# Rebalancing Vector and Scalar work around the MLP start: one operand-form unit per weight split, and the second-norm modulation columns moved inside the last output-projection pair

A Trainium2 kernel in raw Bass, reviewed for correctness before it was run.

## The reference

~~~python
import math
import jax, jax.numpy as jnp
from jax import lax
import numpy as np
D_MODEL = 2048
BATCH = 1
SEQ = 512
DEPTH = 1
GRID_W = 64
HEAD_DIM = 128
MIX_WIDTH = D_MODEL
NA_WIDTH = MIX_WIDTH // 2
DA_WIDTH = MIX_WIDTH - NA_WIDTH
NA_HEADS = NA_WIDTH // HEAD_DIM
DA_HEADS = DA_WIDTH // HEAD_DIM
DA_QK_DIM = HEAD_DIM // 2
NA_WIN_ROWS_MAX = 8
NA_WIN_COLS = 16
T5_BUCKETS = 32
T5_MAX_DIST = 128
D_FF = -(-8 * D_MODEL // (3 * 256)) * 256
Q_BLOCK = 128
EPS = 1e-6
PROJ_WIDTH = 3 * NA_WIDTH + 2 * DA_HEADS * 2 * DA_QK_DIM + DA_WIDTH
kernel_name = "hybrid_na_diffattn_adaln_block"
def rms_norm(x, g):
    xf = x.astype(jnp.float32)
    y = xf * lax.rsqrt(jnp.mean(xf * xf, axis=-1, keepdims=True) + EPS)
    return (y * g.astype(jnp.float32)).astype(x.dtype)
def neighbourhood_attention(q, k, v, rpb):
    B, S, H, dh = q.shape
    rows = S // GRID_W
    kr = min(NA_WIN_ROWS_MAX, rows)
    kc = NA_WIN_COLS
    qg = q.reshape(B, rows, GRID_W, H, dh)
    kg = k.reshape(B, rows, GRID_W, H, dh)
    vg = v.reshape(B, rows, GRID_W, H, dh)
    r = jnp.arange(rows)
    row_start = jnp.clip(r - kr // 2, 0, rows - kr)
    key_rows = row_start[:, None] + jnp.arange(kr)[None, :]
    k_band = kg[:, key_rows]
    v_band = vg[:, key_rows]
    cidx = jnp.arange(GRID_W)
    col_start = jnp.clip(cidx - kc // 2, 0, GRID_W - kc)
    in_win = (cidx[None, :] >= col_start[:, None]) & (cidx[None, :] < col_start[:, None] + kc)
    rel_r = key_rows - r[:, None] + NA_WIN_ROWS_MAX - 1
    rel_c = jnp.clip(cidx[None, :] - cidx[:, None], -(kc - 1), kc - 1) + NA_WIN_COLS - 1
    bias = rpb.astype(jnp.float32)[:, rel_r[:, None, :, None], rel_c[None, :, None, :]]
    s = jnp.einsum('brqhd,brjkhd->bhrqjk', qg, k_band).astype(jnp.float32) * (dh ** -0.5)
    s = s + bias[None]
    s = jnp.where(in_win[:, None, :], s, -jnp.inf)
    p = jax.nn.softmax(s.reshape(B, H, rows, GRID_W, kr * GRID_W), axis=-1)
    p = p.reshape(B, H, rows, GRID_W, kr, GRID_W).astype(v.dtype)
    o = jnp.einsum('bhrqjk,brjkhd->brqhd', p, v_band)
    return o.reshape(B, S, H * dh)
def t5_bucket(rel):
    nb = T5_BUCKETS // 2
    ret = jnp.where(rel > 0, nb, 0)
    n = jnp.abs(rel)
    max_exact = nb // 2
    nf = jnp.maximum(n, 1).astype(jnp.float32)
    large = max_exact + (jnp.log(nf / max_exact) / math.log(T5_MAX_DIST / max_exact)
                         * (nb - max_exact)).astype(jnp.int32)
    large = jnp.minimum(large, nb - 1)
    return ret + jnp.where(n < max_exact, n, large)
def differential_attention(q, k, v, t5_table, lam):
    B, S, H, _, dq = q.shape
    nblk = S // Q_BLOCK
    kpos = jnp.arange(S)
    q_blocks = jnp.moveaxis(q.reshape(B, nblk, Q_BLOCK, H, 2, dq), 1, 0)
    starts = jnp.arange(nblk) * Q_BLOCK
    table = t5_table.astype(jnp.float32)
    scale = dq ** -0.5
    def block_fn(args):
        qb, start = args
        qpos = start + jnp.arange(Q_BLOCK)
        bias = jnp.transpose(table[t5_bucket(kpos[None, :] - qpos[:, None])], (2, 0, 1))
        s = jnp.einsum('bqhmd,bkhmd->bhmqk', qb, k).astype(jnp.float32) * scale
        s = s + bias[None, :, None]
        p = jax.nn.softmax(s, axis=-1)
        a = (p[:, :, 0] - lam * p[:, :, 1]).astype(v.dtype)
        return jnp.einsum('bhqk,bkhd->bqhd', a, v)
    o = lax.map(block_fn, (q_blocks, starts))
    return jnp.moveaxis(o, 0, 1).reshape(B, S, H, v.shape[-1])
def setup_inputs(seed: int = 0) -> dict:
    key = jax.random.key(seed)
    ks = jax.random.split(key, 20)
    f32 = jnp.float32
    D = D_MODEL
    nrm = lambda k, shape, s: jax.random.normal(k, shape, f32) * s
    return {
        "x": nrm(ks[0], (BATCH, SEQ, D), 1.0),
        "c": nrm(ks[1], (BATCH, D), 1.0),
        "w_ada": nrm(ks[2], (DEPTH, D, 6 * D), 0.5 * D ** -0.5),
        "b_ada": nrm(ks[3], (DEPTH, 6 * D), 0.01),
        "norm1_g": 1.0 + nrm(ks[4], (DEPTH, D), 0.02),
        "w_in": nrm(ks[5], (DEPTH, D, PROJ_WIDTH), D ** -0.5),
        "na_rpb": nrm(ks[6], (DEPTH, NA_HEADS, 2 * NA_WIN_ROWS_MAX - 1, 2 * NA_WIN_COLS - 1), 0.5),
        "na_out_g": 1.0 + nrm(ks[7], (DEPTH, NA_WIDTH), 0.02),
        "da_lambda": nrm(ks[8], (DEPTH, 4, DA_QK_DIM), 0.1),
        "da_subln_g": 1.0 + nrm(ks[9], (DEPTH, HEAD_DIM), 0.02),
        "t5_table": nrm(ks[10], (T5_BUCKETS, DA_HEADS), 0.5),
        "w_out": nrm(ks[11], (DEPTH, MIX_WIDTH, D), MIX_WIDTH ** -0.5),
        "norm2_g": 1.0 + nrm(ks[12], (DEPTH, D), 0.02),
        "w_gate": nrm(ks[13], (DEPTH, D, D_FF), D ** -0.5),
        "w_up": nrm(ks[14], (DEPTH, D, D_FF), D ** -0.5),
        "w_down": nrm(ks[15], (DEPTH, D_FF, D), D_FF ** -0.5),
        "final_g": 1.0 + nrm(ks[16], (D,), 0.02),
    }
def reference(x, c, w_ada, b_ada, norm1_g, w_in, na_rpb, na_out_g, da_lambda, da_subln_g,
              t5_table, w_out, norm2_g, w_gate, w_up, w_down, final_g):
    B, S, D = x.shape
    cs = jax.nn.silu(c)
    o1 = NA_WIDTH
    o2 = o1 + NA_WIDTH
    o3 = o2 + NA_WIDTH
    o4 = o3 + DA_HEADS * 2 * DA_QK_DIM
    o5 = o4 + DA_HEADS * 2 * DA_QK_DIM
    for layer in range(DEPTH):
        mod = cs @ w_ada[layer] + b_ada[layer]
        sh1, sc1, g1, sh2, sc2, g2 = jnp.split(mod, 6, axis=-1)
        h = rms_norm(x, norm1_g[layer]) * (1 + sc1[:, None]) + sh1[:, None]
        proj = h @ w_in[layer]
        na_q = proj[..., :o1].reshape(B, S, NA_HEADS, HEAD_DIM)
        na_k = proj[..., o1:o2].reshape(B, S, NA_HEADS, HEAD_DIM)
        na_v = proj[..., o2:o3].reshape(B, S, NA_HEADS, HEAD_DIM)
        da_q = proj[..., o3:o4].reshape(B, S, DA_HEADS, 2, DA_QK_DIM)
        da_k = proj[..., o4:o5].reshape(B, S, DA_HEADS, 2, DA_QK_DIM)
        da_v = proj[..., o5:].reshape(B, S, DA_HEADS, HEAD_DIM)
        na_o = rms_norm(neighbourhood_attention(na_q, na_k, na_v, na_rpb[layer]), na_out_g[layer])
        lam_init = 0.8 - 0.6 * math.exp(-0.3 * layer)
        lp = da_lambda[layer].astype(jnp.float32)
        lam = jnp.exp(jnp.sum(lp[0] * lp[1])) - jnp.exp(jnp.sum(lp[2] * lp[3])) + lam_init
        da_o = differential_attention(da_q, da_k, da_v, t5_table, lam)
        da_o = (rms_norm(da_o, da_subln_g[layer]) * (1.0 - lam_init)).reshape(B, S, DA_WIDTH)
        mix = jnp.concatenate([na_o, da_o], axis=-1) @ w_out[layer]
        x = x + g1[:, None] * mix
        h2 = rms_norm(x, norm2_g[layer]) * (1 + sc2[:, None]) + sh2[:, None]
        ff = (jax.nn.silu(h2 @ w_gate[layer]) * (h2 @ w_up[layer])) @ w_down[layer]
        x = x + g2[:, None] * ff
    return rms_norm(x, final_g)
_drawn_inputs = setup_inputs
def setup_inputs(seed=0):
    import zlib
    import numpy as np
    out = dict(_drawn_inputs(seed))
    spreads = {}
    factors = {'b_ada': 3.978,
     'norm1_g': 8.0,
     'na_out_g': 8.0,
     'da_lambda': 5.745,
     'da_subln_g': 8.0,
     't5_table': 2.825,
     'norm2_g': 8.0,
     'final_g': 2.906}
    for name, (base, spread) in spreads.items():
        noise = np.random.default_rng([zlib.crc32(name.encode()), seed]).standard_normal(out[name].shape)
        drawn = base * np.exp(spread * noise) if base else spread * noise
        out[name] = __import__('jax').numpy.asarray(drawn.astype(out[name].dtype))
    for name, factor in factors.items():
        out[name] = (out[name] * factor).astype(out[name].dtype)
    return out
~~~

## The kernel before

This version passed the check below.

Parts that the change does not touch are left out, as marked.

~~~python
import math
from contextlib import ExitStack
import numpy as np
import concourse.bass as bass
from concourse import mybir
from concourse.alu_op_type import AluOpType as ALU
F32 = mybir.dt.float32
F32R = mybir.dt.float32r
ACT = mybir.ActivationFunctionType
AX = mybir.AxisListType
P = 128
D = 2048
S = 512
KT = D // P
QB = S // P
NH = 16
NAH = 8
GW = 64
WIN = 16
RR, RC = 15, 31
GR = S // GW
TC = GW // QB
SUB = 8
SW = SUB * GR
NSUB = GW // SUB
NA_FROM = (5, 3, 1, 0)
NA_WIDTH = (3, 4, 4, 3)
NA_SKIP = (0, 0, 0, SW)
FF = 5632
FT = FF // P
CH = 4
FC = FT // CH
HALF = KT // 2
NB = 5
H2_ORDER = tuple(range(NB, KT)) + tuple(range(NB))
MAKES = {(1, 3): (0,), (2, 1): (1, 2), (2, 2): (3,), (2, 3): (4, 5), (3, 1): (6,), (3, 2): (7,)}
PW = HALF * P
PH = 7
HS = S // 2
NPL = 4
FS = FT - NPL
NF = 7
PLAIN0 = (0, FT - 2 * PH)
ST0 = 2 * PH
UPDATES = 3
EPS = 1e-6
LAM_INIT = 0.8 - 0.6 * math.exp(-0.3 * 0)
BIG = 1e30
LAG = 1
BW = 2 * (NAH - 1) * GW
RAW_A, RAW_B = 6, 4
FIRST = 2
KA, KB = 8, 7
ROWS = (2, 1, 1, 1, 2, 1, 2, 1, 2, 1, 1, 1, 0, 0)
OUT_AFTER = {1: (0, 1, 2), 2: (3, 4, 5), 3: (6, 7, 8), 5: (9,), 7: (10,), 9: (11,), 11: (12,), 13: (13,)}
NORM_AFTER = {10: (0,), 12: (1, 2), 13: (3,)}
WARM = 10
NK = KA + KB
# ... lines 59 to 61 left out
AO = 8
ADA = {"na4": (6, -6), "da4": (4, 48 - 4 * (NAH + 1))}
ADA_O = 72
MIX_POOL = 8
# ... lines 66 to 68 left out
SHIFT = 4 * HALF
SD0 = DOWN0 + SHIFT
PD2 = SD0 + NF * HALF
PCOLS = PH * P
ORDER = ((0, 0), (0, 1), (1, 0), (1, 1))
BY_HALF = ((1, 0), (1, 1), (0, 0), (0, 1))
BY_TILE = ((0, 0), (1, 0), (0, 1), (1, 1))
RAW_OF = {(0, 0): 0, (0, 1): 2, (1, 0): 3, (1, 1): 1}
GRP0 = NH + KT // 2
PAD = 64
SPLIT_NO = {"A11": 0, "A22": 2, "S3": 3, "S2": 4, "S1": 5, "A12": 6, "S4": 8}
FORM_SLOT = {"A11": 0, "A22": 1, "S2": 0, "S3": 3, "S1": 4, "A12": 1, "S4": 3}
FIRST_SLOT = {"A11": 0, "A22": 4, "A12": 3, "S3": 1, "S2": 0, "S1": 4, "S4": 4}
FIRST_NO = {"A22": -1, "A12": 0, "A11": 3, "S3": 4, "S2": 5, "S1": 6, "S4": 8}
FORM_RAW = {"A11": 0, "A22": 3, "S2": 3, "S3": 0, "S1": 2, "A12": 1, "S4": 1}
# ... lines 84 to 88 left out
def layer(nc, x, c, w_ada, b_ada, norm1_g, w_first, w_in, rpb, na_g, lam_p, sub_g, t5, w_out, norm2_g, w_gu, w_down,
          final_g, out):
    ctx = ExitStack()
    with ctx:
        def sb(name, cols, dt=F32, parts=P):
            return ctx.enter_context(nc.sbuf_tensor(name, [parts, cols], dt))
        def sem(name):
            return ctx.enter_context(nc.semaphore(name))
        def bank(name):
            return ctx.enter_context(nc.psum_tensor(name, [P, S], F32))
        h_at = (nc.sbuf_base + 31) // 32 * 32
        H = sb("H", 2 * KT * S, F32R)
        H_hi, H_lo = H[:, 0:KT * S], H[:, KT * S:2 * KT * S]
        x_at = (nc.sbuf_base + 31) // 32 * 32
        X = sb("X", KT * S)
# ... lines 104 to 116 left out
        modp = sb("modp", 6 * KT * 2)
        mod = sb("mod", 6 * KT)
        st = sb("st", 8)
        bT = sb("bT", 6 * KT)
        gn1, gn2, gfin = sb("gn1", KT), sb("gn2", KT), sb("gfin", KT)
        gna, gsub = sb("gna", NAH), sb("gsub", 1)
        s1, s2 = sb("s1", KT), sb("s2", KT)
        eps, root_warm = sb("eps", 1), sb("root_warm", 1)
        lams = sb("lams", 4 * 64)
        ldot, lexp, nlam = sb("ldot", 2), sb("lexp", 2), sb("nlam", 1)
        rs, rr = sb("rs", 8), sb("rr", 8)
        shift_parts, shift_sum = sb("shift_parts", 2 * NB, F32R), sb("shift_sum", 16)
        nmax = sb("nmax", 8)
        LINE = 128
# ... lines 131 to 137 left out
        TW = HALF * HS
# ... lines 139 to 156 left out
        PT = [[split_att[:, S * (2 * i + w):S * (2 * i + w + 1)] for w in range(2)] for i in range(2)]
# ... lines 158 to 172 left out
        rpb_d = nc.dram_tensor("rpb_d", [2 * PAD + NAH * RR * RC], F32, kind="Internal")
        t5_d = nc.dram_tensor("t5_d", [NAH, 1024], F32, kind="Internal")
        f_d = nc.dram_tensor("f_d", [FT, P, S], F32, kind="Internal")
        keys_d = nc.dram_tensor("keys_d", [NK, P, S], F32, kind="Internal")
        PS = ctx.enter_context(nc.psum_tensor("PS", [P, 2 * S], F32))
# ... lines 178 to 187 left out
        first_in = [sem(f"first_in{i}") for i in range(8)]
        first_dot, ada_dot, kept = sem("first_dot"), sem("ada_dot"), sem("kept")
        mod_in = [sem(f"mod_in{i}") for i in range(4)]
        keys_in = [sem(f"keys_in{i}") for i in range(4)]
# ... lines 192 to 202 left out
        sq_made, sq_summed = sem("sq_made"), sem("sq_summed")
        mod_ready, h_hi, h_ready = sem("mod_ready"), sem("h_hi"), sem("h_ready")
        lam_dot, lam_exp, lam_ready = sem("lam_dot"), sem("lam_exp"), sem("lam_ready")
        log_made, root_made = sem("log_made"), sem("root_made")
# ... lines 207 to 260 left out
        LAND = {"T2": T2, "T3": T3, "T4": T4, "H": (H_hi, H_lo, H_f), "T1": T1}
        IN_H = (("H", 4), ("H", 5), ("H", 6), ("H", 7))
        EARLY = (("T4", 0), ("T4", 1), ("T4", 2), ("T4", 3), ("T2", 0), ("T2", 1), ("T2", 2), ("T2", 3)) + IN_H\
            + (("T3", 0), ("T3", 1))
        LATE = tuple(("H", k) for k in (8, 9, 10, 11, 12, 13, 14, 0, 4, 5, 6, 7, 1, 2))
        LAST = (("T2", 0), ("T2", 1), ("T2", 2), ("T2", 3), ("T3", 0), ("T3", 1), ("T3", 2), ("T3", 3)) + IN_H\
            + (("T1", 0), ("T1", 1))
        HOMES = {"early": EARLY, "late": LATE, "last": LAST}
        ENDING = [(i, h, b) for h in (1, 0) for i in (HALF - 2, HALF - 1) for b in range(2)]
        def ending_no(n):
            return SD0 - 7 + n + 2 * (n >= 6)
        MOVED = tuple(j for j in range(2 * PH) if EARLY[j] != LATE[j])
# ... lines 273 to 275 left out
        RUNS = [("early", 0, 4), ("early", 4, 8), ("early", 8, 12), ("early", 12, 14),
# ... lines 277 to 317 left out
        T_DONE = 6 * HALF
        DONE = KT - 2
        BATCHES = (((0, 7), (7, DONE), (DONE, KT)), ((DONE, KT), (0, 2), (2, 5), (5, 9), (9, DONE)))
# ... lines 321 to 340 left out
        KEY_SLOTS = (0, 1, 4, 5)
        LATE_SLOTS = (2, 3, 0, 1)
# ... lines 343 to 353 left out
        PAIR_SRC = (0, 2, 1, 3)
        PAIR_MIX = [(0, 0), (0, 1), (1, 0), (1, 1)] + PAIR1[4:]
# ... lines 356 to 636 left out
        def _(pe):
# ... lines 638 to 866 left out
            for k in range(NB):
                if k == 2:
                    token_sum(1)
                for b in range(2):
# ... lines 871 to 874 left out
                    tile(Sb[b], w_parts(2 * b), k, H_hi, H_lo, k, k == 0, k == NB - 1)
            pe.wait_ge(mod_ready, 7)
            for k in range(NB):
                pair_k = shift_parts[:, 2 * k:2 * k + 2]
# ... lines 879 to 892 left out
            for f in range(1, NPL):
                for g in range(2):
                    if f > 1:
                        pe.wait_ge(f_made if g else gated, f)
                    for h in range(2):
                        n = 4 * f + (MLP0 + 2 * g + h)
                        if f + g > 1:
                            piece(n, h, Pb[g], H_hi, H_lo, half_kts(h), KT - 1)
                            continue
                        ks = list(half_kts(1)) if h == 0 else list(range(NB, HALF)) + list(range(NB))
                        pe.wait_ge(lo_done, n + 1)
                        for k in ks:
                            if k < NB:
                                pe.wait_ge(mlp_ready, NB + KT - NB + k + 1)
                            mm = tile(Pb[g], w_parts(h), k % HALF, H_hi, H_lo, k, k == HALF, k == NB - 1)
                        mm.then_inc(used, 1)
            def column(src, k0, c0, step):
# ... lines 910 to 971 left out
            OM = (Ob, Mb)
# ... lines 973 to 1054 left out
        def _(act):
# ... lines 1056 to 1204 left out
            def load_small():
                for dst, src in ((gsub, sub_g), (gn2, norm2_g), (gfin, final_g), (gna, na_g)):
                    act.dma_start(dst[:, :], src).then_inc(par_in, 16)
                act.dma_start(lams[:, :], lam_p.partition_broadcast(P)).then_inc(par_in, 16)
# ... lines 1209 to 1247 left out
            def shift_high(k):
                act.wait_ge(xn_made, k // 4 + 1)
                act.activation(H_hi[:, k * S:k * S + S], X[:, k * S:k * S + S], ACT.Identity, bias=mod[:, k:k + 1])\
                    .then_inc(shift_hi, 1)
            keep_raw(0)
# ... lines 1253 to 1314 left out
            split_out(KT // 2, 1, 2, 0)
            act.wait_ge(mod_ready, 5)
            act.wait_ge(used, MLP0 - 1)
            for k in range(NB):
                act.activation(H_hi[:, k * S:k * S + S], X[:, k * S:k * S + S], ACT.Identity, scale=s2[:, k:k + 1])\
                    .then_inc(h2_hi, 1)
            token_root(3)
            def h2_high(i):
                k = H2_ORDER[i]
                act.wait_ge(t_made, i + 1)
                act.activation(H_hi[:, k * S:k * S + S], E0[i % 4], ACT.Identity, bias=mod[:, 3 * KT + k:3 * KT + k + 1])\
                    .then_inc(h2_hi, 1)
            def split_gu(f, j, slot_free=2):
                split(MLP0 + 4 * f + j, j % 2, j, landings(j, f + GRP0), slot_free=slot_free)
            def t_high_half(u):
                for i, t in enumerate((T1, T3, T2, T4)):
                    act.wait_ge(t_step, 6 * u + 3 + i)
# ... lines 1332 to 1339 left out
            h2_high(0)
            h2_high(1)
            act.wait_ge(first_dot, AO * (KT // 2 - 2) + 5)
            split_out(KT // 2, 3, 3, 0)
            for i in range(2, 9):
                h2_high(i)
            split_gu(1, 0, 4)
            for i in range(9, KT - NB):
                h2_high(i)
            split_gu(1, 1)
            act.wait_ge(mod_ready, 12)
            act.activation(gate, E1[0], ACT.Silu, bias=shift_sum[:, 0:1]).then_inc(gated, 1)
            for i in range(KT - NB, KT - 2):
                h2_high(i)
            split_gu(1, 2)
            act.wait_ge(used, MLP0 + 2)
            for i in range(KT - 2, KT):
                h2_high(i)
            for f in range(1, NPL):
                for j in range(3 if f == 1 else 1, 4):
                    split_gu(f, j)
                    for u in MAKES.get((f, j), ()):
                        t_high_half(u)
                act.wait_ge(used, MLP0 + 4 * f + 2)
                act.wait_ge(f_made, f)
                act.activation(gate, Pb[0][:, :], ACT.Silu).then_inc(gated, 1)
                if f < NPL - 1:
                    split_gu(f + 1, 0)
                else:
                    split_loaded(NPL, "A11", STR0 - 1)
            split_loaded(NPL, "A22", STR0)
            def keep_p1(f, first):
                act.wait_ge(used, form_no(f, 1))
                if not first:
                    act.wait_ge(c12_made, 2 * f - (2 * NPL + 1))
                act.activation(p1s, Pb[0][:, 0:S], ACT.Copy).then_inc(p1_kept, 1)
            def keep_11(f):
                act.wait_ge(used, form_no(f, 6))
                act.wait_ge(f_made, f)
                act.activation(gate_a, Pb[0][:, HS:S], ACT.Copy).then_inc(b_kept, 1)
            def silu(f):
                act.wait_ge(c11_made, nth(f))
                act.wait_ge(c12_made, 2 * f - (2 * NPL - 2))
                act.activation(gate, gate, ACT.Silu).then_inc(silu_made, 1)
            def product_set(f, first=False, last=False):
                split_form(f, "S3", summed, 4 * f + (1 - 4 * NPL), form_no(f, 0))
                split_form(f, "S2", summed, 4 * f + (3 - 4 * NPL), form_no(f, 1))
                split_form(f, "S1", summed, 4 * f + (2 - 4 * NPL), form_no(f, 0))
                keep_p1(f, first)
                split_loaded(f, "A12", form_no(f, 2))
# ... lines 1390 to 1540 left out
        def _(dve):
# ... lines 1542 to 1548 left out
            def dot(wt, acc, count_sem):
                half = acc % 2
                dve.tensor_tensor_reduce(wt, wt, csb[:, half * 1024:half * 1024 + 1024], 1.0, 0.0, ALU.mult, ALU.add,
                                         st[:, acc:acc + 1]).then_inc(count_sem, 1)
            def ada(p, form, v):
                u, _ = ada_of(p, form)
                if v == 0:
                    dve.wait_ge(kept, p)
                dve.wait_ge(ada_in[v % 2], 8 * u + 16 * (v // 2 + 1))
                dot(adar[:, (v % 2) * 1024:(v % 2) * 1024 + 1024], v, ada_dot)
# ... lines 1559 to 1582 left out
            def normalise(a, kind, q):
                t0 = score_no(a, kind)
                if kind == "na":
# ... lines 1586 to 1589 left out
                    e = na_scores(q)
                    dve.tensor_scalar(e, e, rr[:, q:q + 1], None, ALU.mult).then_inc(probs, 1)
                    return
                dve.wait_ge(exped, t0 + (2 * q + 2))
# ... lines 1594 to 1596 left out
                l0 = 8 * a - 8 * NAH
                dve.tensor_scalar(rr[:, 2 * q + 1:2 * q + 2], rr[:, 2 * q + 1:2 * q + 2], nlam[:, 0:1], None, ALU.mult)\
                    .then_inc(lam_part, 1)
                dve.wait_ge(lam_part, l0 + (2 * q + 1))
                dve.tensor_scalar(E1[q % 2], E1[q % 2], rr[:, 2 * q + 1:2 * q + 2], None, ALU.mult)\
                    .then_inc(lam_part, 1)
                dve.wait_ge(lam_part, l0 + (2 * q + 2))
                dve.scalar_tensor_tensor(E0[q], E0[q], rr[:, 2 * q:2 * q + 1], E1[q % 2], ALU.mult, ALU.add)\
                    .then_inc(probs, 1)
            def take_v(a):
# ... lines 1607 to 1616 left out
            def q_low(a, bank, kind):
# ... lines 1618 to 1620 left out
                else:
                    lo, q, hi = blocks(q_lo[:, :]), backwards(bank[:, :]), blocks(q_hi.bitcast(F32))
                dve.scalar_tensor_tensor(lo, q, -q_scale(kind), hi, ALU.mult, ALU.subtract).then_inc(q_out, 1)
            def k_low(a, src):
                dve.wait_ge(k_high, a + 1)
                dve.tensor_tensor(k_lo[:, :], src, k_hi.bitcast(F32), ALU.subtract).then_inc(k_out, 1)
            def take_o(a, kind):
# ... lines 1628 to 1633 left out
                dve.wait_ge(o_rstd, a - (NAH - 1))
                dve.scalar_tensor_tensor(dst, backwards(Ob[:, :]), gsub[:, 0:1], backwards(rstd[:, :]), ALU.mult, ALU.mult)\
                    .then_inc(o_out, 1)
            def token_rstd(n, between=None):
# ... lines 1638 to 1645 left out
            def keep(p, form):
                u, each = ada_of(p, form)
                dve.wait_ge(ada_dot, u + each)
                dve.tensor_copy(modp[:, bass.ds(u + 64, each)], st[:, 0:each]).then_inc(kept, 1)
            def na_step4(p, a, pkind, begin=False):
                if begin:
# ... lines 1652 to 1738 left out
            def na_scale(ks):
                for k in ks:
                    xk = X[:, k * S:k * S + S]
                    dve.scalar_tensor_tensor(xk, xk, gna[:, k:k + 1], sqacc[:, :], ALU.mult, ALU.mult)\
                        .then_inc(na_scaled, 1)
            def add_mod(lo, hi, done):
                halves = modp[:, 2 * lo:2 * hi].rearrange("p (n h) -> p n h", h=2)
                dve.tensor_tensor(mod[:, lo:hi], halves[:, :, 0], halves[:, :, 1], ALU.add).then_inc(mod_ready, 1)
                dve.wait_ge(mod_ready, done + 1)
                dve.tensor_tensor(mod[:, lo:hi], mod[:, lo:hi], bT[:, lo:hi], ALU.add).then_inc(mod_ready, 1)
                dve.wait_ge(mod_ready, done + 2)
            dve.memset(ones[:, :], 1.0).then_inc(const_ready, 1)
            dve.memset(nmax[:, :], 0.0).then_inc(const_ready, 1)
            dve.memset(eps[:, :], EPS).then_inc(const_ready, 1)
            dve.wait_ge(par_in, 16 * 2)
            dve.tensor_scalar(mod[:, KT:2 * KT], bT[:, KT:2 * KT], 1.0, None, ALU.add).then_inc(b1_ready, 1)
            dve.wait_ge(b1_ready, 1)
            dve.wait_ge(cs_ready, 1)
            def mod_row(i):
                dve.wait_ge(mod_in[i % 4], 16 * (i // 4 + 1))
                col = KT + i if i < KT else i - KT
                dve.tensor_tensor_reduce(mod_rows[i % 4], mod_rows[i % 4], csb[:, :], 1.0, 0.0, ALU.mult, ALU.add,
                                         modp[:, col:col + 1]).then_inc(mod_dot, 1)
            def scale_column(k):
                dve.wait_ge(mod_dot, k + 1)
                dve.tensor_scalar(s1[:, k:k + 1], modp[:, KT + k:KT + k + 1], mod[:, KT + k:KT + k + 1], gn1[:, k:k + 1],
                                  ALU.add, ALU.mult).then_inc(s1_made, 1)
            def h_low(k):
                dve.wait_ge(h_hi, k + 1)
                dve.scalar_tensor_tensor(H_lo[:, k * S:k * S + S], X[:, k * S:k * S + S], s1[:, k:k + 1],
                                         H_hi[:, k * S:k * S + S].bitcast(F32), ALU.mult, ALU.subtract).then_inc(h_ready, 1)
            def add_squares(g):
                dve.wait_ge(sq_made, 2 * g + 2)
# ... lines 1772 to 1793 left out
            def take_early_key(e):
# ... lines 1795 to 1805 left out
                else:
                    to, by, key = stage_e, rstd[:, :], late_bank(e - KA)[:, :]
                dve.tensor_tensor(to, key, by, ALU.mult).then_inc(key_out, 1)
            def normalise_x(g):
                dve.wait_ge(x_scaled, 4 * g + 4)
                xs = X[:, 4 * g * S:4 * (g + 1) * S].rearrange("p (t n) -> p t n", n=S)
                dve.tensor_tensor(xs, xs, rstd[:, :].unsqueeze(1).broadcast_to([P, 4, S]), ALU.mult).then_inc(xn_made, 1)
            def split_late(i):
                split(KT + i, i % 2, LATE_SLOTS[i % 4])
            def shift_low(k):
                dve.wait_ge(shift_hi, k + 1)
                dve.scalar_tensor_tensor(H_lo[:, k * S:k * S + S], X[:, k * S:k * S + S], mod[:, k:k + 1],
                                         H_hi[:, k * S:k * S + S].bitcast(F32), ALU.add, ALU.subtract)\
                    .then_inc(h_shifted, 1)
            for i in range(2 * KB):
                split_late(i)
                for r in range(ROWS[i]):
                    mod_row(KT + sum(ROWS[:i]) + r)
                for e in OUT_AFTER.get(i, ()):
                    take_early_key(e)
                for g in NORM_AFTER.get(i, ()):
                    normalise_x(g)
            dve.wait_ge(mod_dot, 2 * KT)
            dve.tensor_tensor(mod[:, 0:KT], modp[:, 0:KT], bT[:, 0:KT], ALU.add).then_inc(shift_ready, 1)
            dve.wait_ge(shift_ready, 1)
            dve.wait_ge(par_in, 16 * 7)
            for m in range(2):
                dve.tensor_tensor_reduce(lams[:, 128 * m:128 * m + 64], lams[:, 128 * m:128 * m + 64], lams[:, 128 * m + 64:128 * m + 128],
                                         1.0, 0.0, ALU.mult, ALU.add, ldot[:, m:m + 1]).then_inc(lam_dot, 1)
            dve.tensor_scalar(gsub[:, :], gsub[:, :], 1.0 - LAM_INIT, None, ALU.mult).then_inc(kept, 1)
            dve.memset(na_edge(0)[:, SW:2 * SW], 0.0).then_inc(edge_zero, 1)
            dve.memset(na_edge(3)[:, 0:SW], 0.0).then_inc(edge_zero, 1)
# ... lines 1838 to 1862 left out
            last = NH - 1
            heads_kept = NH - 1
            def mix_low(k):
                dve.wait_ge(mix_hi, k + 1)
# ... lines 1867 to 1881 left out
            mix_low(10)
            split(WO0 + 3, 2, 3)
            mix_low(11)
            turned_low(last, 2)
            mix_low(12)
            turned_low(last, 3)
            mix_low(13)
            mix_low(14)
            dve.wait_ge(kept, heads_kept)
            add_mod(2 * KT, 3 * KT, 0)
            split(WO0 + 4, 0, 0)
            take_o(last, "da")
            mix_low(KT - 1)
            def update_x(m, bank, g0, n_used):
                dve.wait_ge(used, n_used)
                xm = X[:, bass.ds(m * S, S)]
                dve.scalar_tensor_tensor(xm, bank[:, :], mod[:, bass.ds(m + g0, 1)], xm, ALU.mult, ALU.add)\
                    .then_inc(x_new, 1)
            dve.wait_ge(xb_in[0], 16)
            update_x(0, Pb[1], 2 * KT, WO0 + 3)
            update_x(1, Pb[0], 2 * KT, WO0 + 4)
            def keep_out(i):
                dve.wait_ge(first_dot, AO * i)
                dve.tensor_copy(modp[:, bass.ds(AO * i + (64 + ADA_O - AO), AO)], st[:, 0:AO]).then_inc(kept, 1)
            def x_low(k):
                dve.wait_ge(h2_hi, k + 1)
                dve.scalar_tensor_tensor(H_lo[:, k * S:k * S + S], X[:, k * S:k * S + S], s2[:, k:k + 1],
                                         H_hi[:, k * S:k * S + S].bitcast(F32), ALU.mult, ALU.subtract).then_inc(mlp_ready, 1)
            def out_pair(i):
                def ada_out(v):
                    dve.wait_ge(first_in[v], 16 * i)
                    dot(first[v], v, first_dot)
                n = 4 * i + WO0
                final = isinstance(i, int) and i > 1
                split(n + 1, 1, 1)
                dve.wait_ge(kept, i + (heads_kept - 1))
                ada_out(0)
                ada_out(1)
                if final:
                    ada_out(2)
                split(n + 2, 0, 2)
                if isinstance(i, int) and i == 1:
                    for g in range(1, 4):
                        dve.wait_ge(xb_in[g], 16)
                update_x(2 * i, Tb[0], 2 * KT, n + 2)
                if final:
                    split(n + 3, 1, 3)
                    ada_out(3)
                    ada_out(4)
                    ada_out(5)
                    split(n + 4, 0, 0)
                    split(MLP0 + 1, 2, 1)
                    x_low(0)
                    x_low(1)
                else:
                    ada_out(2)
                    split(n + 3, 1, 3)
                    ada_out(3)
                    ada_out(4)
                    ada_out(5)
                    split(n + 4, 0, 0)
                    ada_out(6)
                    ada_out(7)
                    keep_out(i)
                update_x(2 * i + 1, Tb[1], 2 * KT, n + 4)
            out_pair(1)
            with dve.Fori(2, KT // 2 - 1) as i:
                out_pair(i)
            dve.wait_ge(kept, heads_kept + KT // 2 - 2)
            add_mod(3 * KT, 5 * KT, 2)
            dve.scalar_tensor_tensor(s2[:, :], mod[:, 4 * KT:5 * KT], 1.0, gn2[:, :], ALU.add, ALU.mult).then_inc(mod_ready, 1)
            sp_hi, sp_lo = [shift_parts[:, :].rearrange("p (k w) -> p k w", w=2)[:, :, w] for w in range(2)]
            dve.tensor_copy(sp_hi, mod[:, 3 * KT:3 * KT + NB]).then_inc(mod_ready, 1)
            dve.wait_ge(mod_ready, 6)
            dve.tensor_tensor(sp_lo, mod[:, 3 * KT:3 * KT + NB], sp_hi.bitcast(F32), ALU.subtract).then_inc(mod_ready, 1)
            out_pair(KT // 2 - 1)
            x_low(2)
            def last_lows():
                x_low(3)
                x_low(4)
            token_rstd(3, last_lows)
            def scaled(i):
                if i >= KT:
                    return
                k = H2_ORDER[i]
                if i >= 4:
                    dve.wait_ge(mlp_ready, NB + i - 3)
                dve.scalar_tensor_tensor(E0[i % 4], X[:, k * S:k * S + S], s2[:, k:k + 1], rstd[:, :],
                                         ALU.mult, ALU.mult).then_inc(t_made, 1)
            def h2_low(i):
                scaled(i + 2)
                k = H2_ORDER[i]
                dve.wait_ge(h2_hi, NB + i + 1)
                dve.scalar_tensor_tensor(H_lo[:, k * S:k * S + S], E0[i % 4], mod[:, 3 * KT + k:3 * KT + k + 1],
                                         H_hi[:, k * S:k * S + S].bitcast(F32), ALU.add, ALU.subtract)\
                    .then_inc(mlp_ready, 1)
            def split_gu(f, j):
                split(MLP0 + 4 * f + j, j % 2, j)
            def make_t(u):
                s0 = 6 * u
                if u:
                    dve.wait_ge(t_step, s0)
                half = slice(u * HS, u * HS + HS)
                for i, (dst, k) in enumerate(((Ea, u), (Eb, u + HALF))):
                    at = slice(k * S, k * S + S)
                    dve.tensor_tensor(dst, H_hi[:, at].bitcast(F32), H_lo[:, at].bitcast(F32), ALU.add).then_inc(t_step, 1)
                b11, b12, b21, b22 = Ea[:, 0:HS], Ea[:, HS:S], Eb[:, 0:HS], Eb[:, HS:S]
                dve.wait_ge(t_step, s0 + 1)
                dve.tensor_tensor(T1[2][:, half], b11, b12, ALU.subtract).then_inc(t_step, 1)
                dve.wait_ge(t_step, s0 + 2)
                dve.tensor_tensor(T3[2][:, half], b22, b12, ALU.subtract).then_inc(t_step, 1)
                dve.wait_ge(t_step, s0 + 3)
                dve.tensor_tensor(T2[2][:, half], b22, T1[2][:, half], ALU.add).then_inc(t_step, 1)
                dve.wait_ge(t_step, s0 + 5)
                dve.tensor_tensor(T4[2][:, half], T2[2][:, half], b21, ALU.subtract).then_inc(t_step, 1)
            def t_low(u):
                half = slice(u * HS, u * HS + HS)
                for i, (hi, lo, full) in enumerate((T1, T3, T2, T4)):
                    dve.wait_ge(t_hi, 4 * u + i + 1)
                    dve.tensor_tensor(lo[:, half], full[:, half], hi[:, half].bitcast(F32), ALU.subtract).then_inc(t_lo, 1)
            def split_form(f, a, shift=0, first=False):
                dve.wait_ge(hi_done, SD0 + FIRST_NO[a] if first else split_no(f, a, shift))
                hi, lo = form_parts((FIRST_SLOT if first else FORM_SLOT)[a])
                dve.tensor_tensor(lo, raw_form(FORM_RAW[a]), hi.bitcast(F32), ALU.subtract).then_inc(lo_done, 1)
            def add_raw(dst, a, b):
                dve.tensor_tensor(raw_part(dst), raw_part(a), raw_part(b), ALU.add).then_inc(summed, 1)
            def sum_3(f, shift=0):
                dve.wait_ge(raw_in[2], form_landed(2, f, shift))
                add_raw(0, 0, 2)
            def sum_1(f, shift=0):
                dve.wait_ge(raw_in[3], form_landed(3, f, shift))
                add_raw(2, 2, 3)
            def sum_2(f):
                dve.wait_ge(summed, 4 * f - (4 * NPL - 2))
                add_raw(3, 3, 0)
            def sum_4(f):
                dve.wait_ge(summed, 4 * f - (4 * NPL - 3))
                add_raw(1, 1, 3)
            scaled(0)
            scaled(1)
            for i in range(KT - NB):
                h2_low(i)
                if i == 1:
# ... lines 2025 to 2030 left out
            for b in range(2):
                dve.tensor_tensor(E1[b], Sb[b][:, :], rstd[:, :], ALU.mult).then_inc(mod_ready, 1)
            for b in range(2):
                dve.tensor_reduce(shift_sum[:, b:b + 1], shift_bank[b], AX.X, ALU.add).then_inc(mod_ready, 1)
            dve.wait_ge(used, MLP0 + 3)
            dve.wait_ge(mod_ready, 11)
            dve.tensor_tensor(E1[0], E1[0], rest_bank[0][:, :], ALU.add).then_inc(mod_ready, 1)
            split_gu(1, 1)
            for i in range(KT - NB, KT):
                h2_low(i)
                if i == KT - 3:
                    split_gu(1, 2)
            dve.wait_ge(used, MLP0 + 4)
            dve.tensor_tensor(E1[1], E1[1], rest_bank[1][:, :], ALU.add).then_inc(mod_ready, 1)
            dve.wait_ge(mod_ready, 13)
            dve.wait_ge(gated, 1)
            dve.scalar_tensor_tensor(ftile, E1[1], shift_sum[:, 1:2], gate, ALU.add, ALU.mult).then_inc(f_made, 1)
            for v in range(6, AO):
                dve.wait_ge(first_in[v], 16 * (KT // 2 - 1))
                dot(first[v], v, first_dot)
            keep_out(KT // 2 - 1)
            dve.wait_ge(kept, heads_kept + KT // 2 - 1)
            add_mod(5 * KT, 6 * KT, 13)
            dve.wait_ge(mlp_ready, NB + KT)
            for f in range(1, NPL):
                for j in range(3 if f == 1 else 1, 4):
                    split_gu(f, j)
                    for u in MAKES.get((f, j), ()):
                        make_t(u)
                        if u:
                            t_low(u - 1)
                if f == NPL - 1:
                    t_low(HALF - 1)
                if f < NPL - 1:
                    split_gu(f + 1, 0)
                else:
                    split_form(NPL, "A11")
                    sum_3(NPL)
                    sum_1(NPL)
                dve.wait_ge(gated, f + 1)
                dve.wait_ge(used, MLP0 + 4 * f + 4)
                dve.wait_ge(f_stored, 16 * f)
                dve.tensor_tensor(ftile, gate, Pb[1][:, :], ALU.mult).then_inc(f_made, 1)
            def halves(ap):
                return ap.rearrange("p (w c) -> p w c", w=2)
            def u_2(f, shift=0):
                dve.wait_ge(used, form_no(f, 3, shift))
                dve.wait_ge(p1_kept, nth(f))
                dve.tensor_tensor(p1s, Tb[0][:, 0:S], p1s, ALU.subtract).then_inc(u_made, 1)
            def u_2_fold(f):
                dve.wait_ge(u_made, 4 * f - (4 * NPL - 1))
                dve.tensor_tensor(u2, p1s[:, 0:HS], p1s[:, HS:S], ALU.add).then_inc(u_made, 1)
            def u_3a(f, shift=0):
                dve.wait_ge(used, form_no(f, 4, shift))
                dve.wait_ge(u_made, 4 * f - (4 * NPL - 2))
                dve.tensor_tensor(u3, u2, Sb[1][:, 0:HS], ALU.subtract).then_inc(u_made, 1)
            def u_3b(f):
                dve.wait_ge(u_made, 4 * f - (4 * NPL - 3))
                dve.tensor_tensor(u3, u3, Sb[1][:, HS:S], ALU.subtract).then_inc(u_made, 1)
            def c_2(f, shift=0):
                up, part = halves(ftile), PS[:, :].rearrange("p (w h c) -> p w h c", w=2, h=2)
                dve.wait_ge(used, form_no(f, 5, shift))
                dve.wait_ge(u_made, 4 * f - (4 * NPL - 4))
                dve.wait_ge(f_stored, 16 * f) if not shift else dve.wait_ge(x_new, 2 * f + (2 * KT - 2 * FT - 1))
                dve.tensor_tensor(up, u3.unsqueeze(1).broadcast_to([P, 2, HS]), part[:, :, 0, :], ALU.subtract)\
# ... lines 2096 to 2108 left out
            def f_product(f):
                dve.wait_ge(silu_made, nth(f))
                dve.wait_ge(c2_made, 2 * f - (2 * NPL - 2))
                dve.tensor_tensor(ftile, ftile, gate, ALU.mult).then_inc(f_made, 1)
            def product_set(f, first=False, last=False):
                split_form(f, "S3")
# ... lines 2115 to 2241 left out
            def add_x(xp, part, f, b):
                return dve.scalar_tensor_tensor(xp, part, mod[:, bass.ds(2 * f + (5 * KT - 2 * FT + b), 1)], xp,
                                                ALU.mult, ALU.add)
            def x_11a(f):
                dve.wait_ge(used, form_no(f, 6, SHIFT))
# ... lines 2247 to 2375 left out
            def update_half(h, b):
                dve.wait_ge(used, down_no(1, HALF - 1, 2 * h + b) + 1)
                xh = token_half(DONE + b, h)[:, 0]
                dve.scalar_tensor_tensor(xh, half_cols((Tb, (Ob, Mb))[h][b], h), mod[:, 5 * KT + DONE + b:5 * KT + DONE + b + 1],
                                         xh, ALU.mult, ALU.add).then_inc(x_new, 1)
            def add_half(h, b):
                dve.wait_ge(last_sq, 2 * h + b + 2)
# ... lines 2383 to 2388 left out
            def scale_batch(h, k0, k1):
                xs = token_half(k0, h, k1 - k0)
                dve.tensor_tensor(xs, xs, half_cols(rstd, h).unsqueeze(1).broadcast_to([P, k1 - k0, HS]), ALU.mult)\
                    .then_inc(y_made, 1)
            def scale_last(h):
                for b in range(2):
                    xh = token_half(DONE + b, h)[:, 0]
                    dve.scalar_tensor_tensor(xh, xh, gfin[:, DONE + b:DONE + b + 1], half_cols(rstd, h), ALU.mult, ALU.mult)\
                        .then_inc(y_made, 1)
            for q in range(1, 4):
# ... lines 2399 to 2416 left out
        def _(pool):
# ... lines 2418 to 2427 left out
            pool.wait_ge(tab_in, 32)
            pool.tensor_scalar(rpb_rows, rpb_rows, -1.0, None, ALU.mult).then_inc(tab_ready, 1)
            pool.tensor_scalar(t5_cols, t5_cols, -1.0, None, ALU.mult).then_inc(tab_ready, 1)
            pool.wait_ge(tab_ready, 4)
            starts = bucket_starts()
# ... lines 2433 to 2470 left out
            def add_square(k, n):
                xk = X[:, bass.ds(k * S, S)]
                pool.tensor_tensor(sq[:, S:2 * S], xk, xk, ALU.mult).then_inc(pool_sq, 1)
                pool.wait_ge(pool_sq, n + 1)
                pool.tensor_tensor(sqacc[:, :], sqacc[:, :], sq[:, S:2 * S], ALU.add).then_inc(sq_added, 1)
# ... lines 2476 to 2541 left out
def kernel(x, c, w_ada, b_ada, norm1_g, w_in, na_rpb, na_out_g, da_lambda, da_subln_g, t5_table, w_out, norm2_g,
           w_gate, w_up, w_down, final_g):
    import concourse.bacc as bacc
    from concourse.bass_utils import run_bass_kernel_spmd
    def columns(v):
        return np.asarray(v).reshape(-1, P).T
    def pieces(w, blocks):
# ... lines 2549 to 2572 left out
    for name, a in arrays.items():
        a = np.ascontiguousarray(a)
        ins["in_" + name] = a
        args.append(nc.dram_tensor("in_" + name, a.shape, mybir.dt.from_np(a.dtype), kind="ExternalInput").ap())
    args.append(nc.dram_tensor("out_0", (P, KT * S), F32, kind="ExternalOutput").ap())
# ... lines 2578 to 2582 left out
~~~

## The change

The change evens out the work that Vector and Scalar do between weight splits. The eight units that build the T1 to T4 operand forms were bunched two to a split in places. They now go one to a step, with units 1 and 5 placed just after the gate-times-up product of the preceding tile. The block that computes mod columns 3·KT to 5·KT, `s2` and `shift_parts` becomes `columns()` and is called inside the final `out_pair`, so that the first split and two dot products of that pair no longer wait behind it.

~~~diff
--- before.py
+++ after.py
@@ -32,9 +32,9 @@
 FC = FT // CH
 HALF = KT // 2
 NB = 5
 H2_ORDER = tuple(range(NB, KT)) + tuple(range(NB))
-MAKES = {(1, 3): (0,), (2, 1): (1, 2), (2, 2): (3,), (2, 3): (4, 5), (3, 1): (6,), (3, 2): (7,)}
+MAKES = {(1, 3): 0, (2, 0): 1, (2, 1): 2, (2, 2): 3, (2, 3): 4, (3, 0): 5, (3, 1): 6, (3, 2): 7}
 PW = HALF * P
 PH = 7
 HS = S // 2
 NPL = 4
@@ -1357,15 +1357,16 @@
                 h2_high(i)
             for f in range(1, NPL):
                 for j in range(3 if f == 1 else 1, 4):
                     split_gu(f, j)
-                    for u in MAKES.get((f, j), ()):
-                        t_high_half(u)
+                    if (f, j) in MAKES:
+                        t_high_half(MAKES[f, j])
                 act.wait_ge(used, MLP0 + 4 * f + 2)
                 act.wait_ge(f_made, f)
                 act.activation(gate, Pb[0][:, :], ACT.Silu).then_inc(gated, 1)
                 if f < NPL - 1:
                     split_gu(f + 1, 0)
+                    t_high_half(MAKES[f + 1, 0])
                 else:
                     split_loaded(NPL, "A11", STR0 - 1)
             split_loaded(NPL, "A22", STR0)
             def keep_p1(f, first):
@@ -1899,8 +1900,16 @@
                     .then_inc(x_new, 1)
             dve.wait_ge(xb_in[0], 16)
             update_x(0, Pb[1], 2 * KT, WO0 + 3)
             update_x(1, Pb[0], 2 * KT, WO0 + 4)
+            def columns():
+                dve.wait_ge(kept, heads_kept + KT // 2 - 2)
+                add_mod(3 * KT, 5 * KT, 2)
+                dve.scalar_tensor_tensor(s2[:, :], mod[:, 4 * KT:5 * KT], 1.0, gn2[:, :], ALU.add, ALU.mult).then_inc(mod_ready, 1)
+                sp_hi, sp_lo = [shift_parts[:, :].rearrange("p (k w) -> p k w", w=2)[:, :, w] for w in range(2)]
+                dve.tensor_copy(sp_hi, mod[:, 3 * KT:3 * KT + NB]).then_inc(mod_ready, 1)
+                dve.wait_ge(mod_ready, 6)
+                dve.tensor_tensor(sp_lo, mod[:, 3 * KT:3 * KT + NB], sp_hi.bitcast(F32), ALU.subtract).then_inc(mod_ready, 1)
             def keep_out(i):
                 dve.wait_ge(first_dot, AO * i)
                 dve.tensor_copy(modp[:, bass.ds(AO * i + (64 + ADA_O - AO), AO)], st[:, 0:AO]).then_inc(kept, 1)
             def x_low(k):
@@ -1917,8 +1926,9 @@
                 dve.wait_ge(kept, i + (heads_kept - 1))
                 ada_out(0)
                 ada_out(1)
                 if final:
+                    columns()
                     ada_out(2)
                 split(n + 2, 0, 2)
                 if isinstance(i, int) and i == 1:
                     for g in range(1, 4):
@@ -1946,15 +1956,8 @@
                 update_x(2 * i + 1, Tb[1], 2 * KT, n + 4)
             out_pair(1)
             with dve.Fori(2, KT // 2 - 1) as i:
                 out_pair(i)
-            dve.wait_ge(kept, heads_kept + KT // 2 - 2)
-            add_mod(3 * KT, 5 * KT, 2)
-            dve.scalar_tensor_tensor(s2[:, :], mod[:, 4 * KT:5 * KT], 1.0, gn2[:, :], ALU.add, ALU.mult).then_inc(mod_ready, 1)
-            sp_hi, sp_lo = [shift_parts[:, :].rearrange("p (k w) -> p k w", w=2)[:, :, w] for w in range(2)]
-            dve.tensor_copy(sp_hi, mod[:, 3 * KT:3 * KT + NB]).then_inc(mod_ready, 1)
-            dve.wait_ge(mod_ready, 6)
-            dve.tensor_tensor(sp_lo, mod[:, 3 * KT:3 * KT + NB], sp_hi.bitcast(F32), ALU.subtract).then_inc(mod_ready, 1)
             out_pair(KT // 2 - 1)
             x_low(2)
             def last_lows():
                 x_low(3)
@@ -1998,8 +2001,12 @@
                 half = slice(u * HS, u * HS + HS)
                 for i, (hi, lo, full) in enumerate((T1, T3, T2, T4)):
                     dve.wait_ge(t_hi, 4 * u + i + 1)
                     dve.tensor_tensor(lo[:, half], full[:, half], hi[:, half].bitcast(F32), ALU.subtract).then_inc(t_lo, 1)
+            def t_forms(u):
+                make_t(u)
+                if u:
+                    t_low(u - 1)
             def split_form(f, a, shift=0, first=False):
                 dve.wait_ge(hi_done, SD0 + FIRST_NO[a] if first else split_no(f, a, shift))
                 hi, lo = form_parts((FIRST_SLOT if first else FORM_SLOT)[a])
                 dve.tensor_tensor(lo, raw_form(FORM_RAW[a]), hi.bitcast(F32), ALU.subtract).then_inc(lo_done, 1)
@@ -2054,12 +2061,10 @@
             dve.wait_ge(mlp_ready, NB + KT)
             for f in range(1, NPL):
                 for j in range(3 if f == 1 else 1, 4):
                     split_gu(f, j)
-                    for u in MAKES.get((f, j), ()):
-                        make_t(u)
-                        if u:
-                            t_low(u - 1)
+                    if (f, j) in MAKES:
+                        t_forms(MAKES[f, j])
                 if f == NPL - 1:
                     t_low(HALF - 1)
                 if f < NPL - 1:
                     split_gu(f + 1, 0)
@@ -2070,8 +2075,10 @@
                 dve.wait_ge(gated, f + 1)
                 dve.wait_ge(used, MLP0 + 4 * f + 4)
                 dve.wait_ge(f_stored, 16 * f)
                 dve.tensor_tensor(ftile, gate, Pb[1][:, :], ALU.mult).then_inc(f_made, 1)
+                if f < NPL - 1:
+                    t_forms(MAKES[f + 1, 0])
             def halves(ap):
                 return ap.rearrange("p (w c) -> p w c", w=2)
             def u_2(f, shift=0):
                 dve.wait_ge(used, form_no(f, 3, shift))
~~~

## The check

The check is the build for the chip, then a run in the instruction-level simulator with its race detector on. The run must end, and the outputs must be finite and agree with the reference within bounds. The ways it can end:

A. it passes
B. a data race: two accesses to the same memory (SBUF, PSUM or DRAM) that nothing orders, a PSUM bank conflict among them
C. a semaphore race: a wait that different increments can meet, or an increment or clear that is not ordered with a wait and can change what the wait sees
D. deadlock or hang: instructions wait on each other for ever, whether the build finds the cycle, the simulator stops, or the run times out
E. NaN or inf turns up in an output or on the way
F. wrong values: finite, but they differ from the reference by more than the check allows
G. a read of memory that was never written or still holds another tile's data, or an access out of bounds
H. the build refuses the kernel: no space, an operand or instruction that the hardware rules do not allow, or a check of the builder such as low-precision accumulation
I. the chip stops the program with an error

## The review, before the run

**Order of the form units (most risk).** The two engines must run the same sequence.

- Scalar: split(1,3), high 0, Silu for f=1, split(2,0), high 1, split(2,1), high 2, split(2,2), high 3, split(2,3), high 4, Silu for f=2, split(3,0), high 5, split(3,1), high 6, split(3,2), high 7, split(3,3).
- Vector: low half of (1,3), make 0, low half of (2,0), `ftile` for f=1, make 1 and `t_low(0)`, low half of (2,1), make 2 and `t_low(1)`, and so on. Make 5 follows `ftile` for f=2, and `t_low(HALF - 1)` closes f=3.

Units 0 to 7 appear once each and in order on both engines. `t_step` therefore still reaches 48, and `t_hi` and `t_lo` 32. `MAKES[f + 1, 0]` is read only for f=1 and 2 and both keys exist. (3,3) is absent and is guarded by `in MAKES`.

**Deadlock.** The first new edge is that the high half of (2,1) follows high 1. High 1 waits for `t_step` 9 to 12 from make 1. Make 1 sits behind `dve.wait_ge(gated, f + 1)` = 2, `used` ≥ MLP0+8 and `f_stored` ≥ 16.
- Scalar issues the second `gated` before split(2,0).
- `used` MLP0+8 needs only the f=1 pieces, whose splits are all earlier. For f=1 TensorE skips the `if f > 1` wait.
- No f=1 work needs the high half of (2,1). The low half of (2,1) already came after that `ftile`.

For unit 5, `gated` 3 precedes high 5, and `used` MLP0+12 needs splits up to (2,3), all issued earlier. `t_low(u - 1)` waits for `t_hi` 4u, which Scalar produces before the split preceding high u, or earlier. No cycle appears.

**Buffers of the forms.** `make_t` only reads H, which Vector finished at `dve.wait_ge(mlp_ready, NB + KT)`.
- `Ea` and `Eb` are rewritten only after `dve.wait_ge(t_step, s0)`.
- Unit 1 moves ahead of the low half of (2,1). The only order lost is the wait on that split's `hi_done`. Scalar's work before it was already ordered by `gated` 2 and the (2,0) split.
- `T2[2]` is read for T4 in the same `make_t`, before any `t_low` of that unit.
- If `Ea` or `Eb` shared space with `gate`, each Silu still follows a high unit that waited for the last step of the preceding make, but the next make follows the Vector read of `gate` only in program order.
- `ftile` is still being stored while make 1 runs. The old order allowed that too.

**Product and banks.** `ftile` keeps its waits and runs before the moved unit, so `f_made` is not delayed by it. `Pb[0]` and `Pb[1]` keep their `gated` and `f_made` guards.

**`columns()`.** In the final pair i=7, so `kept` ≥ 7+14 = 21. The wait inside is 15+8−2 = 21, the same value.
- It reads `modp[:, 96:160]`. `keep_out(i)` writes from 128+8i, so i=3 fills up to 160, and later copies land at 160 and above.
- `mod_ready` goes 3, 4, 5 (`s2`), 6 (`sp_hi`), 7 (`sp_lo`), with nothing in between. The later waits 11, 12 and 13 keep their meaning.
- Scalar's `act.wait_ge(mod_ready, 5)` and TensorE's wait for 7 guard the consumers. Vector's `x_low` is ordered behind Scalar through `h2_hi`.
- Before it, Vector now also does `split(n + 1, 1, 1)` and two dots. These need an earlier high half and `first_in` loads, none of which comes after Scalar's wait.
- The dots write `st`, while `columns()` reads `modp`, so there is no overlap.
- `update_x` reads only mod columns 2·KT to 3·KT.

**Numerics and shapes.** Every operand, access pattern and rounding step is unchanged.

**Least trusted place.** `t_forms(MAKES[f + 1, 0])` after `ftile`, because the allocation of `Ea`, `Eb` and the T buffers is in left-out lines. A left-out use of the old tuple form of `MAKES` would break the build, but none is visible.

A 0.88, B 0.04, C 0.01, D 0.03, E 0.005, F 0.015, G 0.01, H 0.008, I 0.002

Forecast: A

## The result

The version passed the check. It also gave the right result on a Trainium2 chip.

## Which parts matter

Each of these was run through the same check:

- the change without its part at lines 1921 to 1956 (from `ada_out(2)`) of the kernel before: passed the check

## Why

The version passed the check. The change without its part at lines 1921 to 1956, so with the modulation block left in its old place, passed too. The new order of the form units therefore passes both on its own and together with `columns()`. Every slip described below is not run.

**Unit sequence.** On both engines the inner loop starts at `j = 3` for f=1 and at `j = 1` otherwise, so of the keys of `MAKES` it meets (1,3), (2,1), (2,2), (2,3), (3,1) and (3,2). That gives units 0, 2, 3, 4, 6, 7. The keys (2,0) and (3,0) are never met there. They are served by `t_high_half(MAKES[f + 1, 0])` on Scalar and `t_forms(MAKES[f + 1, 0])` on Vector.
- Each unit gives `t_step` six increments, and `t_high_half(u)` waits for `6 * u + 3 + i`, so the numbers fit only if no unit is skipped.
- Without the extra calls on both engines, `make_t(2)` would wait for `t_step` 12 when only unit 0 had counted, and would hang at 6.

**New cross-engine edge.** On Vector, `dve.wait_ge(gated, f + 1)` stands before `t_forms(MAKES[f + 1, 0])`. On Scalar, the Silu that increments `gated` stands before `t_high_half(MAKES[f + 1, 0])`. The `gated` waits before make 1 (`gated` 2) and make 5 (`gated` 3) thus do not depend on the high half of the unit they hold back.
- If the Scalar call stood above the Silu, Scalar would wait at `t_step` 9 before the Silu, while Vector would wait for `gated` 2 before make 1. That is a deadlock.
- The other waits of the `ftile` product before make 1 are `used` MLP0+8 and `f_stored` 16. They concern f=1 pieces and the first stored tile, and every f=1 split comes earlier in the code.

**Buffers of the units.** `if u: dve.wait_ge(t_step, s0)` keeps `Ea` and `Eb` until the previous unit's last read. The T parts are written by halves of their own, and `t_low` waits for `t_hi` 4u+i+1. In this loop Scalar rewrites `gate` only after `act.wait_ge(f_made, f)`.

**Columns.** `final = isinstance(i, int) and i > 1` lets `columns()` run only for i=7, the `out_pair(KT // 2 - 1)` call.
- The pair's own wait is `kept` ≥ 7+14 = 21, and the wait inside is 15+8−2 = 21.
- It reads `modp[:, 96:160]`. `keep_out(4)` starts at column 160, so later copies do not touch it.
- `mod_ready` still runs 3, 4, 5 (`s2`), 6, 7, with no other increment in between. Scalar's wait for 5 and TensorE's for 7 still meet the same instructions.
- Vector reaches `columns()` before `x_low(0)`. On Scalar, `act.wait_ge(mod_ready, 5)` stands before the first `h2_hi`. If `columns()` stood after `x_low(0)`, Vector would wait for `h2_hi` 1 and Scalar for `mod_ready` 5, for ever.
- `split(n + 1, 1, 1)` now precedes it, with n+1 = WO0+29. Scalar's last split before the `mod_ready` wait is `split_out(KT // 2, 1, 2, 0)`. By its arguments this matches Vector's later `split(MLP0 + 1, 2, 1)`, so the high half needed here comes earlier. The body of `split_out` is left out, so this numbering is inferred.

**Not settled.** Where `Ea`, `Eb` and T1 to T4 lie in SBUF is left out. That moving unit 1 earlier and unit 5 later meets no other user of those bytes rests on the two passes. No time was shown, so whether the spread gains anything is open. `columns()` moved without the new unit order was not run.

## On a chip

The version also gave the right result on a Trainium2 chip, as the result states; the number of runs is not shown. The Trainium skill's page "VectorE: DVE Perf Modes" says that the chip's drain does not make a same-engine read after write safe. In the moved code the wait for `kept` 21, the waits inside `add_mod`, and the wait for `mod_ready` 6 before `sp_lo`, cover those reads.

## The review in hindsight

The review was right. The deciding step was to list all eight units on Scalar and on Vector, with the Silu and `ftile` in place, and then to follow the new edges, from high 1 back to make 1 and from high 5 back to make 5 and their waits, to the end. The `kept` 21 = 21 and `mod_ready` 3 to 7 counts closed the second half.

One step was thin. Of the work now ahead of `columns()`, the review says it needs high halves and loads, "none of which comes after Scalar's wait", without a number or a line. That is a place where moving the block could have made a deadlock. For the high half the printed code allows a firmer argument: Vector needs that of WO0+29, while the Scalar split just before the wait matches MLP0+1, a later piece. The loads that `first_in` counts are issued in left-out lines, so for them only the run shows that none waits behind Scalar. The review also left out why `columns()` must stand ahead of `x_low(0)`.

It named the left-out allocation of `Ea`, `Eb` and the T buffers as the least trusted place. That was fair, and only the runs close it.

## What to carry to other kernels

When work moves within two engines' programs that hand each other results, write both new orders side by side and follow each new wait back to the increment that meets it. A producer must not stand behind a wait whose increment its consumer issues only later. Where waits use absolute counts per unit, check that every table key is reached by some loop trip or explicit call, once and in the same order on both engines. For a block that increments a shared semaphore, check that no other increment has come between its old and new place and that its consumers' numbers still meet the same instructions.
